# A change to a kernel

A Trainium2 kernel in raw Bass. Each change is traced through the code before it is run; then its result is given, and at the end why.

## The inputs

From the reference program:

~~~python
D_MODEL = 1024
BATCH = 1
SEQ = 256
DEPTH = 2
CHUNK = 64
Q_BLOCK = 128
HEAD_DIM = 64
N_HEADS_DIFF = 4
N_HEADS_SB = 4
N_HEADS_FOX = 4
DIFF_VDIM = 2 * HEAD_DIM
WIDTH_DIFF = N_HEADS_DIFF * DIFF_VDIM
WIDTH_SB = N_HEADS_SB * HEAD_DIM
WIDTH_FOX = N_HEADS_FOX * HEAD_DIM
N_BRANCH = 3
ROPE_THETA = 10000.0
N_EXPERTS = 8
TOP_K = 2
D_FF = 3584
ALPHA = (2 * DEPTH) ** 0.25
BETA = (8 * DEPTH) ** -0.25
N_DENSE = (DEPTH + 1) // 2
N_MOE = DEPTH // 2
SPLIT_SIZES = (
    N_HEADS_DIFF * 2 * HEAD_DIM,
    N_HEADS_DIFF * 2 * HEAD_DIM,
    WIDTH_DIFF,
    WIDTH_SB, WIDTH_SB, WIDTH_SB,
    WIDTH_FOX, WIDTH_FOX, WIDTH_FOX,
    N_HEADS_FOX,
    N_BRANCH * D_MODEL,
)
N_IN = sum(SPLIT_SIZES)
kernel_name = "hybrid_diff_stickbreak_fox_moe_deepnorm"
~~~

The reference program's inputs, by name, type and shape:

~~~text
x: float32 [1, 256, 1024]
ln_in_g: float32 [1024]
ln_in_b: float32 [1024]
w_in: float32 [2, 1024, 6148]
b_forget: float32 [2, 4]
lam_q1: float32 [2, 64]
lam_k1: float32 [2, 64]
lam_q2: float32 [2, 64]
lam_k2: float32 [2, 64]
diff_norm_g: float32 [2, 128]
w_up_diff: float32 [2, 512, 1024]
w_up_sb: float32 [2, 256, 1024]
w_up_fox: float32 [2, 256, 1024]
w_out: float32 [2, 1024, 1024]
ln_mix_g: float32 [2, 1024]
ln_mix_b: float32 [2, 1024]
ln_ffn_g: float32 [2, 1024]
ln_ffn_b: float32 [2, 1024]
w_gate_dense: float32 [1, 1024, 3584]
w_up_dense: float32 [1, 1024, 3584]
w_down_dense: float32 [1, 3584, 1024]
w_router: float32 [1, 1024, 8]
b_router: float32 [1, 8]
w_gate_moe: float32 [1, 8, 1024, 3584]
w_up_moe: float32 [1, 8, 1024, 3584]
w_down_moe: float32 [1, 8, 3584, 1024]
~~~

## The kernel

This version passes the check below. Parts that the changes do not touch are left out, as marked.

~~~python
import math
from collections import namedtuple
from contextlib import ExitStack
import numpy as np
import concourse.bass as bass
from concourse import mybir
F32 = mybir.dt.float32
F32R = mybir.dt.float32r
I32 = mybir.dt.int32
ALU = mybir.AluOpType
ACT = mybir.ActivationFunctionType
AX = mybir.AxisListType.X
P = 128
D = 1024
SEQ = 256
DEPTH = 2
TILES = SEQ // P
KT = D // P
CHUNK = 64
HD = 64
N_EXP = 8
D_FF = 3584
FC = D_FF // 512
# ... lines 24 to 29 stand in the diff
MIX_BASE = [0, MIX_UNITS + ITEM_UNITS]
DENSE_BASE = MIX_UNITS
MOE_BASE = 2 * MIX_UNITS + ITEM_UNITS
U_F, U_GATE, U_UP, U_OUT = 12, 14, 26, 32
SLOTS_A, SLOTS = 7, 16
FIRST_SLOTS = (10, 11, 2, 3, 4, 5, 8, 9, 12, 13, 16, 17, 20, 21, 6, 7, 0, 1, 14, 15, 18, 19)
IN_CAT, IN_UPPER, IN_ACT = 20, 21, 18
RING = tuple(slot for slot in FIRST_SLOTS if slot < SLOTS)
LOOP_SLOTS = 14
HRING, MOE_HRING = 4, 3
KIND = "SSBSSBSS"
POS_RANK = [0, 7, 1, 6, 5, 2, 4, 3]
FIRST_EXPERT = N_EXP - 1
CAP = {"B": 128, "S": 64}
SEQUENCE = [(kind, position) for position, kind in enumerate(KIND)]
STATIC_ITEMS = len(SEQUENCE) - 1
ITEM_AT = [MOE_BASE + ITEM_UNITS * i for i in range(len(SEQUENCE))]
LOOP_BASE = ITEM_AT[STATIC_ITEMS]
LEVELS = 3
OVER, PLACES = 5, LEVELS * N_EXP
POSITIONS = 8 + OVER
Groups = namedtuple("Groups", "width units gate up down")
WHOLE = Groups([1024, 1024, 1024, 512], [4, 4, 4, 2], [0, 8, 20, 32], [4, 12, 24, 34], [16, 28, 36, 40])
SMALL_MIX = 1920
RT = 824
GROUPS = [("diff", 1), ("sb", 1), ("fox", 1), ("diff", 0), ("sb", 0), ("fox", 0)]
BANK = [2, 2, 4, 2, 4, 2]
Q_BLK = {"diff": 0, "sb": 8, "fox": 12}
K_BLK = {"diff": 4, "sb": 10, "fox": 14}
CAT_OFF = {"diff": 0, "sb": 512, "fox": 768}
FREED_BY = [0, 1, 1, 2, 3, 4]
ROUNDS_BEFORE = [0, 2, 4, 6, 7, 8]
ROUNDS = 9
JOB = [(0, 0, 2), (0, 1, 3), (1, 0, 4), (1, 1, 5)]
HEADS_JOB = [(1, 0, 4), (1, 1, 5), (0, 0, 2), (0, 1, 4)]
MERGED_JOB = [(0, 0, 6), (1, 0, 7), (0, 1, 4), (1, 1, 5)]
LATE_JOB = [(0, 0, 4), (0, 1, 5), (1, 0, 6), (1, 1, 7)]
SCATTER_BANKS = (4, 5, 6, 7)
COLS = {}
N_CONST = 0
for _name, _n in (("ident", P), ("tri", TILES * SEQ), ("iota", P), ("iota64", P), ("iota8", N_EXP),
                  ("lower", N_EXP * N_EXP), ("tie", N_EXP), ("posrank", N_EXP), ("caps", PLACES), ("overj", OVER),
                  ("mfox", 256), ("mdiff", 256), ("msb", 256),
                  ("cos", TILES * HD), ("sin", TILES * HD), ("negsel", NF * P)):
    COLS[_name] = (N_CONST, N_CONST + _n)
    N_CONST += _n
PARAM_LOADS = 6
def mix_words(k):
    if U_F <= k < U_GATE:
        return 4 * NF
    return 1024 if U_UP <= k < U_OUT and (k - U_UP) % 3 else 2048
def constants():
    c = np.zeros((P, N_CONST), np.float32)
    def put(name, value):
        a, b = COLS[name]
        c[:, a:b] = np.broadcast_to(value, (P, b - a))
    p = np.arange(P)
    s = np.arange(SEQ)
    put("ident", np.eye(P))
    put("tri", np.concatenate([(p[:, None] + P * k <= s[None, :]) for k in range(TILES)], 1))
    put("iota", p[None, :] + 1)
    put("iota64", p[None, :] % 64 + 1)
    put("iota8", np.arange(N_EXP)[None, :])
    put("lower", np.tril(np.ones((N_EXP, N_EXP)), -1).reshape(1, -1))
    put("tie", np.array([1e6 if e == FIRST_EXPERT else 7.0 - e for e in range(N_EXP)])[None, :])
    put("posrank", np.array(POS_RANK)[None, :])
    put("caps", np.array([CAP[k] + CAP["S"] * i for i in range(LEVELS) for k in KIND])[None, :])
    put("overj", np.arange(OVER)[None, :])
    q, k = p[:, None] + P, np.arange(SEQ)[None, :]
    put("mfox", np.where(k <= q, 0.0, NEG))
    put("mdiff", np.where(k // CHUNK <= q // CHUNK, 0.0, NEG))
    put("msb", np.where(k < q, 0.0, NEG))
    half = HD // 2
    inv = (np.float32(10000.0) ** (-np.arange(half, dtype=np.float32) / np.float32(half))).astype(np.float32)
    ang = (s.astype(np.float32)[:, None] * inv[None, :]).astype(np.float32)
# ... lines 105 to 111 stand in the diff
    def put(k, w, r0, r1, c0, c1):
        part = w[:, r0:r1, c0:c1].reshape(DEPTH, -1, P, c1 - c0).transpose(0, 2, 1, 3)
        stream[:, k, :, 0:mix_words(k)] = part.reshape(DEPTH, P, -1)
    for hk in range(2):
        r = 512 * hk
        for cc in range(6):
            put(2 * cc + hk, w_in, r, r + 512, 512 * cc, 512 * cc + 512)
            put(U_GATE + 2 * cc + hk, w_in, r, r + 512, QKV + NF + 512 * cc, QKV + NF + 512 * cc + 512)
        put(U_F + hk, w_in, r, r + 512, QKV, QKV + NF)
        for cc in range(2):
            put(U_OUT + 2 * hk + cc, w_out, r, r + 512, 512 * cc, 512 * cc + 512)
    for cc in range(2):
        for b, w in enumerate((w_up_diff, w_up_sb, w_up_fox)):
            put(U_UP + 3 * cc + b, w, 0, w.shape[1], 512 * cc, 512 * cc + 512)
    return stream
def item_stream(w_gate, w_up, w_down):
    n = w_gate.shape[0]
    stream = np.empty((n, ITEM_UNITS, P, 2048), w_gate.dtype)
    for f in range(FC):
        k = 6 * f - 2 if f else 0
        for j, w in enumerate((w_gate, w_up)):
            part = w[0, :, 512 * f:512 * f + 512].reshape(2, 4, P, 512).transpose(0, 2, 1, 3)
            stream[0, k + 2 * j:k + 2 * j + 2] = part.reshape(2, P, 2048)
        k = 6 * f + 8 if f < FC - 1 else ITEM_UNITS - 2
        part = w_down[0, 512 * f:512 * f + 512, :].reshape(2, 2, P, D).transpose(0, 2, 1, 3)
        stream[0, k:k + 2] = part.reshape(2, P, 2048)
    w0 = 0
    for g in range(4):
        width, units = WHOLE.width[g], WHOLE.units[g]
        for k, w in ((WHOLE.gate[g], w_gate), (WHOLE.up[g], w_up)):
            part = w[1:, :, w0:w0 + width].reshape(n - 1, units, KT // units, P, width)
# ... lines 143 to 182 left out
def build(nc, x, consts, ln_in, w_mix, b_forget, lam_qk, diff_g,
          ln_mix, ln_ffn, w_router, b_router, w_item, out):
    with ExitStack() as ctx:
        cursor = [18 * 1024]
        def at(name, shape, dt, offset):
            return nc.alloc_sbuf_tensor_at(name, shape, dt, offset=offset)
        def size(shape):
            return (int(np.prod(shape[1:])) * 4 + 31) // 32 * 32
        def place(name, shape, dt=F32):
            offset = cursor[0]
            cursor[0] += size(shape)
            return at(name, shape, dt, offset)
        top = 229344 // 64 * 64
        ring_b_at = top - (SLOTS - SLOTS_A - 1) * 8192
        def place_in_b(slot):
            return 14 - slot + 2 * (slot % 2)
        def ring_at(slot):
            return ring_a_at + slot * 8192 if slot <= SLOTS_A else ring_b_at + place_in_b(slot) * 8192
        ring_a_at = cursor[0]
        cursor[0] += SLOTS_A * 8192
        raw_a = at("raw_a", [P, SLOTS_A + 1, 2048], F32, ring_a_at)
        lo_a = at("lo_a", [P, SLOTS_A + 1, 2048], F32R, ring_a_at)
        w_hi_at = cursor[0]
        w_hi = place("w_hi", [P, HRING, 2048], F32R)
        h = place("h", [P, TILES, D])
        act_at = cursor[0]
        act_hi = place("act_hi", [P, KT, SEQ], F32R)
        act_lo = place("act_lo", [P, KT, SEQ], F32R)
        cat_at = cursor[0]
        cat = place("cat", [P, TILES, D])
        small = place("small", [P, 64])
# ... lines 214 to 220 stand in the diff
        prob_even = place("prob_even", [P, 2048])
        prob_odd = place("prob_odd", [P, 1024])
        gates_at = top - 56 * 1024
        assert cursor[0] <= gates_at, cursor[0]
        cursor[0] = gates_at
        gates = place("gates", [P, TILES, 3, D])
        sb_tmp = place("sb_tmp", [P, 1024])
        wT = place("wT", [P, 2, 4, P])
        v_sb = place("v_sb", [P, TILES, D])
        qkT_at = cursor[0]
        qkT = place("qkT", [P, 16, SEQ])
        assert cursor[0] <= top, cursor[0]
        q_stage = at("q_stage", [P, 2, TILES, 512], F32, p_at)
        ln_gb = at("ln_gb", [P, 2, D], F32, p_at)
        hd_hi = at("hd_hi", [P, KT, SEQ], F32R, qkT_at)
        hd_lo = at("hd_lo", [P, KT, SEQ], F32R, qkT_at + KT * SEQ * 4)
        cursor[0] = gates_at
        d_sig = place("d_sig", [P, TILES, 512])
        d_hid = place("d_hid", [P, TILES, 512])
        dhid_hi = place("dhid_hi", [P, 2, TILES, 4, P], F32R)
        dhid_lo = place("dhid_lo", [P, 2, TILES, 4, P], F32R)
        assert cursor[0] <= gates_at + TILES * 3 * D * 4
        ln_gb_last = at("ln_gb_last", [P, 2, D], F32, ring_at(LAST_PARAMS))
        raw_x = at("raw_x", [P, 2, 2048], F32, w_hi_at + 2 * 8192)
        raw_upper = at("raw_upper", [P, 2048], F32, w_hi_at + 8192)
        raw_cat = at("raw_cat", [P, 2048], F32, cat_at)
        raw_act = at("raw_act", [P, 2, 2048], F32, act_at)
        raw_b = at("raw_b", [P, SLOTS - SLOTS_A - 1, 2048], F32, ring_b_at)
        lo_b = at("lo_b", [P, SLOTS - SLOTS_A - 1, 2048], F32R, ring_b_at)
        x_rt = at("x_rt", [P, KT, SEQ], F32, act_at)
        cursor[0] = act_at
# ... lines 252 to 255 left out
        cursor[0] = shared_at
        rt = place("rt", [P, RT])
        sig_at = cursor[0]
        sig = place("sig", [P, 1024])
        hid_at = cursor[0]
        hid = place("hid", [P, 1024])
        d_at = cursor[0]
        d_hi = place("d_hi", [P, D], F32R)
        d_lo = at("d_lo", [P, D], F32R, hid_at)
        d_end = at("d_end", [P, D], F32, d_at)
        hidT = at("hidT", [P, 6, P], F32, d_at)
        prod = at("prod", [P, 512], F32, sig_at + 512 * 4)
        scat = place("scat", [P, TILES, P], F32R)
        gath = place("gath", [P, TILES, P])
        x_small = at("x_small", [P, KT, 64], F32, cst_at + COLS["tri"][0] * 4)
        assert cursor[0] <= ring_b_at, (cursor[0], ring_b_at)
# ... lines 272 to 282 left out
        def raw_pair(slot):
            if slot >= SLOTS:
                return (raw_act if slot == IN_ACT else raw_x).rearrange("p a n -> p (a n)")
            both = raw_a[:, slot:slot + 2, :] if slot <= SLOTS_A else raw_b[:, place_in_b(slot):place_in_b(slot) + 2, :]
            return both.rearrange("p a n -> p (a n)")
        def w_lo(slot):
            return lo_a[:, slot, :] if slot <= SLOTS_A else lo_b[:, place_in_b(slot), :]
        def w_upper(g):
            return f_hi[:, F_PART[g], :] if g in F_PART else w_hi[:, HI_SLOT[g], :]
        def c(name):
            a, b = COLS[name]
            return cst[:, a:b]
        ident = c("ident")
        iota = c("iota")
        tri = c("tri").rearrange("p (k s) -> p k s", k=TILES)
        used, used_mix = [0], [0]
        sq = sb_tmp[:, 0:512]
        def scratch(n):
            a = used_mix[0]
            used_mix[0] += n
            return small_mix[:, a:a + n]
        def kept(n):
            a = used[0]
            used[0] += n
            return small[:, a:a + n]
        lamq = scratch(DEPTH * 4 * HD).rearrange("p (l m d) -> p l m d", l=DEPTH, m=4)
        diffg = scratch(P)
        bfc = scratch(DEPTH)[0:NF, :]
        diffg2 = scratch(DEPTH * P).rearrange("p (l f) -> p l f", l=DEPTH)
        lam_s = scratch(2)
        lam_e = scratch(2)
        lam = scratch(1)
# ... lines 315 to 320 stand in the diff
        psum_s = scratch(8)
        rsum = scratch(8)
        f_row = scratch(SEQ)[0:NF, :]
        assert used_mix[0] <= SMALL_MIX, used_mix[0]
        b_rt = kept(N_EXP)
        mv = kept(TILES * 2).rearrange("p (t m) -> p t m", t=TILES)
        bst = kept(TILES * 12).rearrange("p (t c m) -> p t c m", t=TILES, c=2)
        rv = kept(4)
        idle = kept(1)
        rr = kept(4)
        rn = kept(4)
        half_sums = kept(TILES * 2)
        minus_mean = kept(TILES)
        spread = kept(TILES)
        tiny = kept(1)
        assert used[0] <= 64, used[0]
        rused = [0]
        def route(n):
            a = rused[0]
            rused[0] += n
            return rt[:, a:a + n]
        def by_tile(n):
            return route(TILES * n).rearrange("p (t e) -> p t e", t=TILES)
        logits = by_tile(N_EXP)
        sel = by_tile(N_EXP)
        oh1 = by_tile(N_EXP)
        oh2 = by_tile(N_EXP)
        ahead = by_tile(N_EXP)
        dd = by_tile(1)
        ee = by_tile(1)
        w1 = by_tile(1)
        w2 = by_tile(1)
# ... lines 353 to 374 left out
        def sem(name):
            return ctx.enter_context(nc.semaphore(name))
        s_raw = [sem(f"raw_loaded_{s}") for s in range(SLOTS_A)]
        s_pair = [sem(f"pair_loaded_{s}") for s in range(SLOTS // 2 + 2)]
        s_in_cat = sem("unit_in_cat_loaded")
        s_in_upper = sem("unit_in_upper_loaded")
        s_last = [sem(f"block_{j}_of_last_unit_loaded") for j in range(2)]
        s_hi = sem("hi_split")
        s_lo = sem("lo_split")
        s_used = sem("unit_used")
        s_cst = sem("const_loaded")
        s_par = sem("params_loaded")
        s_x = [sem(f"x_loaded_{t}") for t in range(TILES)]
        s_id = sem("ident_loaded")
        s_gbf = sem("first_ln_params_loaded")
        s_gb = sem("ln_params_loaded")
        s_gbl = sem("last_ln_params_loaded")
        s_lnd = sem("ln_params_used")
        s_h = sem("h_ready")
        s_tp = sem("transposed")
        s_tph = sem("transposed_hi")
        s_tpl = sem("transposed_lo")
        s_y = sem("first_tile_summed")
        s_rv = sem("variance_ready")
        s_rr = sem("root_ready")
        s_mn = sem("mean_ready")
        s_sq = sem("squares_summed")
        s_idle = sem("one_ready")
        s_lam = sem("lambda_sums")
        s_lame = sem("lambda_exps")
        s_rope = sem("rope_done")
        s_qev = sem("qkv_copied")
        s_qt = sem("qk_transposed")
        s_qte = sem("qk_copied")
        s_fx = sem("forget_logit")
# ... lines 410 to 415 stand in the diff
        s_sbl = sem("sb_log_done")
        s_ei = sem("exp_input")
        s_ex = sem("exp_done")
        s_w = sem("weights_ready")
        s_wt = sem("weights_transposed")
        s_wte = sem("weights_copied")
        s_pv = sem("pv_done")
        s_pve = sem("pv_copied")
        s_rms = sem("rms_done")
        s_gl = sem("gate_logits_copied")
        s_sg = sem("gates_done")
        s_gm = sem("branches_gated")
        s_pch = sem("first_branches_added")
        s_half = sem("first_branches_of_right_half_added")
        s_mrg = sem("merged")
        s_dsig = sem("dense_sigmoid")
        s_dgs = sem("dense_silu")
        s_dhd = sem("dense_hidden")
        s_dtr = sem("dense_hidden_transposed")
        s_dth = sem("dense_hidden_hi")
        s_dtl = sem("dense_hidden_lo")
        s_rta = sem("router_tokens_copied_left")
        s_rtv = sem("router_tokens_copied_right")
        s_lg = sem("router_logits")
        s_rd = sem("router_gap")
        s_re = sem("router_exp")
        s_sel = sem("experts_selected")
        s_rk = sem("ranks_summed")
        s_tab = sem("items_listed")
        s_S = sem("gather_matrix")
        s_ga = sem("tokens_gathered")
# ... lines 447 to 483 left out
        class Item:
            def __init__(self, i, turn=None):
# ... lines 486 to 493 left out
                self.at = ITEM_AT[i]
            def unit(self, k):
                return self.at + k if self.turn is None else self.turn * ITEM_UNITS + (self.at + k)
            def split(self, k):
                return SPLIT_INDEX[self.at + k]
            def arrival(self, k):
                semaphore, n = arrival(self.at + k)
# ... lines 501 to 504 left out
            def hi_slot(self, k):
                return HI_SLOT[self.at + k]
            def hi_free(self, k):
                return HI_BEFORE[self.at + k] + 1
# ... lines 509 to 526 left out
        def scores_of(g):
            m, keys = groups_of(*GROUPS[g])
            half = m * keys // 2
# ... lines 530 to 540 left out
        def _(sp):
# ... lines 542 to 574 left out
            sp.dma_start(cst[:, P:N_CONST], consts[:, P:N_CONST]).then_inc(s_cst, 16)
# ... lines 576 to 622 left out
        def _(pool):
            pool.wait_ge(s_raw[3], 16)
            pool.dma_start(lamq, lam_qk.rearrange("(o l) m d -> o l m d", o=1).to_broadcast([P, DEPTH, 4, HD])).then_inc(s_par, 16)
# ... lines 626 to 642 left out
        def _(act):
            link_count = [0]
            def link(ins):
                link_count[0] += 1
                ins.then_inc(s_ach, 1)
                act.wait_ge(s_ach, link_count[0])
# ... lines 649 to 680 left out
            def mixer(l):
# ... lines 682 to 729 left out
                def exps_first(g):
                    kind, t = GROUPS[g]
                    m, keys = groups_of(kind, t)
                    if kind == "sb":
# ... lines 734 to 736 left out
                        buf = prob(g)[:, 0:m * keys]
# ... lines 738 to 740 left out
                def exps(g):
                    kind, t = GROUPS[g]
                    m, keys = groups_of(kind, t)
                    act.wait_ge(s_ei, l * 6 + (g + 1))
                    buf = prob(g)
                    if kind == "sb":
                        nc.scalar.activation(buf[:, 0:m * keys], sb_tmp[:, 0:m * keys], ACT.Exp).then_inc(s_ex, 1)
                        return
                    for j in range(m):
                        ins = nc.scalar.activation(buf[:, j * keys:(j + 1) * keys], buf[:, j * keys:(j + 1) * keys],
# ... lines 751 to 871 left out
            def item(it, before=None, split_from=0, residual=None):
                def splits(first, last, of=it):
                    for k in range(first, last + 1):
                        if of is None or not of.big:
                            return
                        slot = slot_of(of.at + k)
# ... lines 878 to 973 left out
        def _(dve):
            link_count = [0]
            def link(ins):
                link_count[0] += 1
                ins.then_inc(s_dch, 1)
                dve.wait_ge(s_dch, link_count[0])
            def split(g, n=2048):
                slot = slot_of(g)
                dve.wait_ge(s_hi, SPLIT_INDEX[g] + 1)
                nc.vector.tensor_tensor(w_lo(slot)[:, 0:n], raw(slot)[:, 0:n],
                                        w_upper(g)[:, 0:n].bitcast(F32), ALU.subtract).then_inc(s_lo, 1)
# ... lines 985 to 997 left out
            def normalise(src, t, gb):
# ... lines 999 to 1001 left out
                for cols in halves:
                    ins = nc.vector.scalar_tensor_tensor(h[:, t, cols], src[:, t, cols], mv[:, t, 0:1], gb[:, 0, cols],
                                                         ALU.subtract, ALU.mult)
# ... lines 1005 to 1073 left out
            def transposed_lo(job, hi, lo, steps=range(4), layout=JOB):
                for step in steps:
# ... lines 1076 to 1078 left out
                    nc.vector.tensor_tensor(lo[part], ps[:, bank, :].rearrange("p (k n) -> p k n", k=4),
                                            hi[part].bitcast(F32), ALU.subtract).then_inc(s_tpl, 1)
            def mixer(l):
# ... lines 1082 to 1084 left out
                def rope(cc):
                    dve.wait_ge(s_used, nb + (2 * cc + 2))
                    for t in range(TILES):
                        src = ps[:, 2 * cc + t, :].rearrange("p (m h d) -> p m h d", m=8, h=2)
                        dst = q_stage[:, cc, t, :].rearrange("p (m h d) -> p m h d", m=8, h=2)
                        swp = sb_tmp[:, 512 * (t % 2):512 * (t % 2) + 512].rearrange("p (m h d) -> p m h d", m=8, h=2)
                        def table(name, hh):
                            a = COLS[name][0] + HD * t + HD // 2 * hh
                            return cst[:, a:a + HD // 2].unsqueeze(1).to_broadcast([P, 8, HD // 2])
                        for hh in range(2):
                            nc.vector.tensor_tensor(dst[:, :, hh, :], src[:, :, hh, :], table("cos", hh), ALU.mult)
                            ins = nc.vector.tensor_tensor(swp[:, :, hh, :], src[:, :, 1 - hh, :], table("sin", hh), ALU.mult)
# ... lines 1097 to 1112 left out
                nc.vector.tensor_scalar(f_x, ps[0:NF, 6, 0:SEQ], bfc[:, l:l + 1], None, ALU.add).then_inc(s_fx, 1)
                dve.wait_ge(s_fln, l + 1)
                link(nc.vector.scalar_tensor_tensor(f_l, f_x, 0.0, f_l, ALU.min, ALU.subtract))
                nc.vector.tensor_tensor_scan(f_row, f_l, f_l, 0.0, ALU.add, ALU.min).then_inc(s_Fr, 1)
                dve.wait_ge(s_lame, l + 1)
                link(nc.vector.tensor_tensor(lam, lam_e[:, 0:1], lam_e[:, 1:2], ALU.subtract))
                link(nc.vector.tensor_scalar(neg_lam, lam, LAM_INIT[l], -1.0, ALU.add, ALU.mult))
                def group_first(g):
                    kind, t = GROUPS[g]
                    m, keys = groups_of(kind, t)
                    buf = prob(g)[:, 0:m * keys]
                    b3 = buf.rearrange("p (m k) -> p m k", m=m)
                    mask = c("m" + kind)[:, SEQ - keys:SEQ]
                    mask3 = mask.unsqueeze(1).to_broadcast([P, m, keys])
# ... lines 1127 to 1129 left out
                    def score(j):
                        pos = place_of(g, j)
                        o = pos % (m // 2) * keys
                        return z[:, pos // (m // 2), o:o + keys]
                    dve.wait_ge(s_sc, l * 6 + (g + 1))
                    if kind == "sb":
                        u = sb_tmp[:, 0:m * keys]
# ... lines 1137 to 1144 left out
                        ins = nc.vector.tensor_tensor(halves(u), z, halves(buf), ALU.subtract)
# ... lines 1146 to 1161 left out
                    link(nc.vector.tensor_reduce(negmax[:, 0:m], b3, AX, ALU.max, negate=True))
                    dve.sem_inc(s_ei, 1)
                def group_last(g):
                    kind, t = GROUPS[g]
                    m, keys = groups_of(kind, t)
                    if kind == "sb":
                        return
                    b3 = prob(g)[:, 0:m * keys].rearrange("p (m k) -> p m k", m=m)
                    dve.wait_ge(s_ex, l * 6 + (g + 1))
                    link(nc.vector.reciprocal(rsum[:, 0:m], psum_s[:, 0:m]))
                    if kind == "diff":
                        link(nc.vector.tensor_scalar(rsum[:, 4:8], rsum[:, 4:8], neg_lam, None, ALU.mult))
                    ins = nc.vector.tensor_tensor(b3, b3, rsum[:, 0:m].unsqueeze(2).to_broadcast([P, m, keys]), ALU.mult)
                    if kind == "diff":
                        link(ins)
                        ins = nc.vector.tensor_tensor(b3[:, 0:4, :], b3[:, 0:4, :], b3[:, 4:8, :], ALU.add)
                    ins.then_inc(s_w, 1)
                def rms(g, meanwhile=None):
                    t = GROUPS[g][1]
                    o = cat[:, t, 0:512]
                    o3 = o.rearrange("p (h v) -> p h v", h=4)
                    dve.wait_ge(s_pve, l * 6 + (g + 1))
                    link(nc.vector.tensor_tensor(sq, o, o, ALU.mult))
                    link(nc.vector.tensor_reduce(rv[:, 0:4], sq.rearrange("p (h v) -> p h v", h=4), AX, ALU.add))
                    nc.vector.tensor_scalar(rv[:, 0:4], rv[:, 0:4], 0.25 / P, 0.25e-6, ALU.mult, ALU.add).then_inc(s_rv, 1)
                    if meanwhile:
                        meanwhile()
                    refine(4, rn[:, 0:4])
                    link(nc.vector.tensor_tensor(o3, o3, rn[:, 0:4].unsqueeze(2).to_broadcast([P, 4, P]), ALU.mult))
                    nc.vector.tensor_tensor(o3, o3, diffg.unsqueeze(1).to_broadcast([P, 4, P]), ALU.mult).then_inc(s_rms, 1)
                split(nb + U_GATE + 3)
# ... lines 1193 to 1198 stand in the diff
                    group_first(g)
                    split(nb + U_GATE + 2 * g + 3, words(U_GATE + 2 * g + 3))
                    group_last(g)
                    if g == 4:
                        group_first(5)
                    split(nb + U_GATE + 2 * g + 4, words(U_GATE + 2 * g + 4))
                    if g == 2:
                        rms(0)
                split(nb + U_UP + 1, words(U_UP + 1))
                group_last(5)
                rms(3, lambda: transposed_lo(l * 4 + 1, hd_hi, hd_lo, (0, 1), HEADS_JOB))
                split(nb + U_UP + 2, words(U_UP + 2))
                transposed_lo(l * 4 + 1, hd_hi, hd_lo, (2, 3), HEADS_JOB)
                def gated(cc, b):
                    dve.wait_ge(s_used, nb + (U_UP + 3 * cc + b + 1))
                    for t in range(TILES):
                        dve.wait_ge(s_sg, l * 4 + (2 * cc + t + 1))
                        gate = gates[:, t, b, 512 * cc:512 * cc + 512]
                        ins = nc.vector.tensor_tensor(gate, gate, ps[:, 2 * b + t, :], ALU.mult)
                    ins.then_inc(s_gm, 1)
                for b in range(3):
                    split(nb + U_UP + b + 3, words(U_UP + b + 3))
                    gated(0, b)
                dve.wait_ge(s_gm, l * 6 + 3)
                for t in range(TILES):
                    dve.wait_ge(s_pch, l * 2 + (t + 1))
                    m = cat[:, t, 0:512]
                    nc.vector.tensor_tensor(m, m, gates[:, t, 2, 0:512], ALU.add).then_inc(s_mrg, 1)
                split(nb + U_OUT, words(U_OUT))
                gated(1, 0)
# ... lines 1229 to 1260 left out
            def dense():
# ... lines 1262 to 1273 left out
                def hidden_lo(f):
                    dve.wait_ge(s_dth, f + 1)
                    nc.vector.tensor_tensor(dhid_lo[:, f % 2].rearrange("p t b n -> p t (b n)"), ps[:, 2:4, :],
                                            dhid_hi[:, f % 2].rearrange("p t b n -> p t (b n)").bitcast(F32), ALU.subtract).then_inc(s_dtl, 1)
# ... lines 1278 to 1302 left out
            def copy_down_lo(it):
                for half in range(2):
                    cols = slice(512 * half, 512 * half + 512)
                    dve.wait_ge(s_dA, it.n * 2 + (half + 1))
                    nc.vector.tensor_tensor(d_lo[:, cols], ps[:, 4 + half, :], d_hi[:, cols].bitcast(F32), ALU.subtract).then_inc(s_dV, 1)
# ... lines 1308 to 1315 left out
            def tokens_lo(n, banks):
                for b in range(2):
                    dve.wait_ge(s_xh, n * 2 + (b + 1))
                    nc.vector.tensor_tensor(x_lo[:, 4 * b:4 * b + 4, :], ps[:, banks[b], :].rearrange("p (k n) -> p k n", k=4),
                                            x_hi[:, 4 * b:4 * b + 4, :].bitcast(F32), ALU.subtract).then_inc(s_xl, 1)
# ... lines 1321 to 1328 left out
            def item(it, before=None, split_from=0, lists=None):
                def splits(first, last, of=it):
                    for k in range(first, last + 1):
                        if of is None or not of.big:
                            return
                        slot = slot_of(of.at + k)
                        parts = WHOLE_UNIT if k else UNIT_PIECES
                        for piece, cols in enumerate(parts):
                            dve.wait_ge(s_hi, of.split(k) + 2 - len(parts) + piece)
                            nc.vector.tensor_tensor(w_lo(slot)[:, cols], raw(slot)[:, cols], w_hi[:, of.hi_slot(k), cols].bitcast(F32),
                                                    ALU.subtract).then_inc(s_lo, 1)
# ... lines 1340 to 1357 left out
                def hidden_lo(g):
                    if it.big:
                        n = it.of.width[g] // P
                        dve.wait_ge(s_th, it.n * 4 + (g + 1))
                        nc.vector.tensor_tensor(hid_lo[:, 0:n, :].rearrange("p b n -> p (b n)"),
                                                sums(6, n * P),
                                                hid_hi[:, 0:n, :].rearrange("p b n -> p (b n)").bitcast(F32), ALU.subtract).then_inc(s_tl, 1)
# ... lines 1365 to 1386 left out
                hidden_lo(0)
                dve.wait_ge(s_sT, it.n + 1)
                gather_matrix(column(item_rk, it.next_col()), it.x_big())
                if not it.big:
                    dve.wait_ge(s_sTe, it.n + 1)
                    nc.vector.memset(ps[64:128, 4, :], 0.0)
                    nc.vector.memset(ps[0:64, 5, :], 0.0).then_inc(s_zr, 1)
                splits_to(6)
                gate_silu(1)
                splits_to(7)
                if lists and lists[3]:
                    lists[3]()
                splits_to(8)
                hidden(1)
                splits_to(9)
                if lists and lists[4]:
                    lists[4]()
                splits_to(10)
                hidden_lo(1)
                splits_to(11)
                gate_silu(2)
                splits_to(12)
                hidden(2)
                splits_to(13)
                hidden_lo(2)
                splits_to(14)
                gate_silu(3)
                splits_to(15)
                hidden(3)
                splits_to(16)
                hidden_lo(3)
# ... lines 1418 to 1423 stand in the diff
                cols = slice(512 * piece, 512 * piece + 512)
                dve.wait_ge(s_hi, piece + 1)
                nc.vector.tensor_tensor(w_lo(slot_of(0))[:, cols], raw(slot_of(0))[:, cols],
                                        w_upper(0)[:, cols].bitcast(F32), ALU.subtract).then_inc(s_lo, 1)
            def first_normalise(t):
                halves = [slice(0, 512), slice(512, 1024)]
                for cols in halves:
                    ins = nc.vector.scalar_tensor_tensor(h[:, t, cols], h[:, t, cols], mv[:, t, 0:1], ln_gb[:, 0, cols],
                                                         ALU.subtract, ALU.mult)
                link(ins)
                for cols in halves:
                    nc.vector.scalar_tensor_tensor(h[:, t, cols], h[:, t, cols], rn[:, t:t + 1], ln_gb[:, 1, cols],
                                                   ALU.mult, ALU.add).then_inc(s_h, 1)
            for t in range(TILES):
                dve.wait_ge(s_x[t], 16)
                for b in range(2):
                    statistics(h, t, b)
                link(nc.vector.bn_aggr(mv[:, t, :], bst[:, t].rearrange("p c m -> p (c m)")))
            nc.vector.tensor_scalar(rv[:, 0:TILES], mv[:, :, 1], 1e-5, 0.25, ALU.add, ALU.mult).then_inc(s_rv, 1)
            refine(TILES, rn[:, 0:TILES])
            dve.wait_ge(s_gbf, 16)
            first_normalise(0)
            transposed_lo(0, act_hi, act_lo, (0,))
            first_split(0)
            first_split(1)
            transposed_lo(0, act_hi, act_lo, (1,))
            first_split(2)
            first_split(3)
            first_normalise(1)
            transposed_lo(0, act_hi, act_lo, (2,))
            split(1)
            transposed_lo(0, act_hi, act_lo, (3,))
            dve.wait_ge(s_h, norm_done(0, TILES - 1, 1))
            dve.sem_inc(s_lnd, 1)
            split(2)
            dve.wait_ge(s_cst, 16)
            mixer(0)
            dense()
            mixer(1)
            nc.vector.memset(tab, 0.0)
            nc.vector.tensor_copy(vals[:, 4, :], c("iota8"))
            e16 = [P, TILES, N_EXP]
            e88 = [P, N_EXP, N_EXP]
            e288 = [P, TILES, N_EXP, N_EXP]
            def wide(a):
                return a.to_broadcast(e16)
            dve.wait_ge(s_lg, 1)
            link(nc.vector.tensor_tensor(logits, ps[:, 0:TILES, 0:N_EXP], b_rt.unsqueeze(1).to_broadcast(e16), ALU.add))
            other, own = logits.unsqueeze(2).to_broadcast(e288), logits.unsqueeze(3).to_broadcast(e288)
            lower = c("lower").rearrange("p (a b) -> p a b", a=N_EXP).unsqueeze(1).to_broadcast(e288)
            nc.vector.tensor_tensor(pair_gt, other, own, ALU.is_gt)
            link(nc.vector.tensor_tensor(pair_eq, other, own, ALU.is_equal))
            link(nc.vector.tensor_tensor(pair_eq, pair_eq, lower, ALU.mult))
            link(nc.vector.tensor_tensor(pair_gt, pair_gt, pair_eq, ALU.add))
            link(nc.vector.tensor_reduce(ahead, pair_gt, AX, ALU.add))
            link(nc.vector.tensor_scalar(sel, ahead, 1.5, None, ALU.is_lt))
            dve.sem_inc(s_sel, 1)
            link(nc.vector.tensor_scalar(oh1, ahead, 0.0, None, ALU.is_equal))
            link(nc.vector.tensor_tensor(oh2, sel, oh1, ALU.subtract))
            link(nc.vector.tensor_tensor(ahead, oh2, oh1, ALU.subtract))
            link(nc.vector.tensor_tensor(ahead, ahead, logits, ALU.mult))
            nc.vector.tensor_reduce(dd.rearrange("p t e -> p (t e)"), ahead, AX, ALU.add).then_inc(s_rd, 1)
            dve.wait_ge(s_rk, 1)
            link(nc.vector.tensor_tensor(rkm, ps[:, 6, 0:TILES * N_EXP].rearrange("p (t e) -> p t e", t=TILES), sel, ALU.mult))
            gather_matrix(lambda t: rkm[:, t, FIRST_EXPERT:FIRST_EXPERT + 1], False)
            link(nc.vector.tensor_copy(cnt, ps[:, 7, 0:N_EXP]))
            def positions():
                link(nc.vector.scalar_tensor_tensor(key, cnt, 8.0, c("tie"), ALU.mult, ALU.add))
                pair = prod[:, 0:64].rearrange("p (a b) -> p a b", a=N_EXP)
# ... lines 1493 to 1523 left out
            def overflow():
# ... lines 1525 to 1528 left out
                nc.vector.tensor_tensor(halves[:, 0:2], item_rk[:, :, 0:N_EXP].unsqueeze(2).to_broadcast([P, 2, LEVELS, N_EXP]),
                                        caps.unsqueeze(1).to_broadcast([P, 2, LEVELS, N_EXP]), ALU.subtract)
                link(nc.vector.tensor_copy(halves[:, 2:5], tab[:, 2:5, 0:N_EXP].unsqueeze(2).to_broadcast([P, 3, LEVELS, N_EXP])))
                link(nc.vector.tensor_tensor_scan(inc, ov2, ov2, 0.0, ALU.add, ALU.max))
                link(nc.vector.tensor_tensor(exc, inc, ov2, ALU.subtract))
# ... lines 1534 to 1580 left out
        def _(pe):
            def product(dst, xh, xl, wh, wl, start, stop):
                nc.tensor.matmul(dst, xh, wh, start=start, stop=False)
                nc.tensor.matmul(dst, xh, wl, start=False, stop=False)
                return nc.tensor.matmul(dst, xl, wh, start=False, stop=stop)
# ... lines 1586 to 1648 left out
            def mixer(l):
# ... lines 1650 to 1659 left out
                def unit_pair(cc, parts_of):
                    g = nb + 2 * cc
                    pe.wait_ge(s_lo, SPLIT_INDEX[g + 1] + 1)
                    for c0, t, bank, o in parts_of:
                        for kt in range(KT):
                            wh, wl = parts(g + kt // 4)
                            a = kt % 4 * 512 + c0
                            dst = ps[:, bank, o:o + 256]
                            if t is None:
                                ins = product(dst, wh[:, a:a + P], wl[:, a:a + P], act_hi[:, kt, :], act_lo[:, kt, :],
                                              kt == 0, kt == KT - 1)
                            else:
                                ins = product(dst, act_hi[:, kt, t * P:t * P + P], act_lo[:, kt, t * P:t * P + P],
# ... lines 1673 to 1681 left out
                    if cc in (4, 5):
                        pe.wait_ge(s_qev, l * 4 + (cc - 3))
                    b = 2 * (cc % 2)
                    turned = [(P * k, None, b + k // 2, 256 * (k % 2)) for k in range(4)]
                    if 0 < cc < 3:
                        for hk in range(2):
                            unit(nb + 2 * cc + hk, (b, b + 1), range(4 * hk, 4 * hk + 4), 512, act_hi, act_lo, hk == 0, hk == 1)
                    elif cc == 3:
                        unit_pair(cc, turned)
                    elif cc == 4:
                        unit_pair(cc, [(0, t, b, 256 * t) for t in range(TILES)] + turned[2:])
                    elif cc == 5:
                        unit_pair(cc, turned[:2] + [(256, t, b + 1, 256 * t) for t in range(TILES)])
                    if cc in (1, 2):
                        qk_transposes(cc - 1)
                for hk in range(2):
                    g = nb + U_F + hk
                    pe.wait_ge(s_lo, SPLIT_INDEX[g] + 1)
                    wh, wl = parts(g)
                    for j in range(4):
                        kt = 4 * hk + j
                        ins = product(ps[0:NF, 6, 0:SEQ], wh[:, NF * j:NF * j + NF], wl[:, NF * j:NF * j + NF],
                                      act_hi[:, kt, :], act_lo[:, kt, :], kt == 0, kt == KT - 1)
                    ins.then_inc(s_used, 1)
                def scores(g):
                    kind, t = GROUPS[g]
                    m, keys = groups_of(kind, t)
                    if g == 0:
                        pe.wait_ge(s_qte, l * 2 + 2)
                        pe.wait_ge(s_qev, l * 4 + 4)
# ... lines 1712 to 1718 stand in the diff
                        o = pos % (m // 2) * keys
                        return z[:, pos // (m // 2), o:o + keys]
                    for blk in range(m // 2):
                        for j in (2 * blk, 2 * blk + 1):
                            r = HD * (j % 2)
                            q = qkT[r:r + HD, Q_BLK[kind] + blk, t * P:t * P + P]
                            k = qkT[r:r + HD, K_BLK[kind] + blk, 0:keys]
# ... lines 1726 to 1733 stand in the diff
                    m, keys = groups_of(kind, t)
                    buf = prob(g)
                    if kind == "sb":
                        pe.wait_ge(s_ex, l * 6 + (g + 1))
                    else:
                        pe.wait_ge(s_w, l * 4 + {0: 1, 2: 2, 3: 3, 5: 4}[g])
                    if g == 0:
                        pe.wait_ge(s_Fc, l + 1)
                    else:
                        pe.wait_ge(s_pve, l * 6 + (g if t else g - 1))
                    for r in range(t + 1):
                        for hh in range(4):
                            o = (hh if kind == "diff" else place_of(g, hh)) * keys + r * P
                            ins = nc.tensor.transpose(ps[:, turned_bank(g, r), hh * P:hh * P + P], buf[:, o:o + P], ident)
                        ins.then_inc(s_wt, 1)
                def heads(g):
                    kind, t = GROUPS[g]
                    pe.wait_ge(s_wte, l * ROUNDS + (ROUNDS_BEFORE[g] + t + 1))
                    width = P if kind == "diff" else HD
                    for hh in range(4):
                        for r in range(t + 1):
                            v0 = CAT_OFF[kind] + hh * width
                            ins = nc.tensor.matmul(ps[:, heads_bank(g), hh * width:(hh + 1) * width],
                                                   wT[:, turned_bank(g, r) - 6, hh, :],
                                                   v_sb[:, r, v0:v0 + width], start=(r == 0), stop=(r == t))
                    ins.then_inc(s_pv, 1)
                def gate_unit(g, hk):
                    unit(nb + U_GATE + 2 * g + hk, (0, 1), range(4 * hk, 4 * hk + 4), 512, act_hi, act_lo, hk == 0, hk == 1)
                pe.wait_ge(s_qev, l * 4 + 3)
                gate_unit(0, 0)
                scores(0)
                gate_unit(0, 1)
                pe.wait_ge(s_Fr, l + 1)
                for t in range(TILES):
                    ins = nc.tensor.transpose(ps[:, 7, NF * t:NF * t + NF], f_row[:, t * P:t * P + P], ident[0:NF, 0:NF])
# ... lines 1769 to 1913 left out
            def item(it, before=None):
                def project(g, first, bank, second_half=None):
                    units, width = it.of.units[g], it.of.width[g]
                    n, cols = KT // units, min(512, width)
                    for u in range(units):
# ... lines 1919 to 1921 left out
                        slot = slot_of(it.at + k)
# ... lines 1923 to 1948 left out
                def down(g, units=None):
# ... lines 1950 to 1955 left out
                    for u in units or range(it.of.units[g]):
                        k = it.of.down[g] + u
                        slot = slot_of(it.at + k)
# ... lines 1959 to 2063 left out
def kernel(**inputs):
# ... lines 2065 to 2069 left out
    sent = {
# ... lines 2071 to 2075 left out
        "lam_qk": _np.stack([a["lam_q1"], a["lam_k1"], a["lam_q2"], a["lam_k2"]], axis=1),
        "diff_g": a["diff_norm_g"],
        "ln_mix": _np.stack([a["ln_mix_g"], a["ln_mix_b"]], axis=1),
        "ln_ffn": _np.stack([a["ln_ffn_g"], a["ln_ffn_b"]], axis=1),
# ... lines 2080 to 2091 left out
    args.append(nc.dram_tensor("out_h", (1, SEQ, D), F32, kind="ExternalOutput").ap())
# ... lines 2093 to 2095 left out
~~~

## The check

Each version is built for the chip and then run in the instruction-level simulator with its race detector on. The run must end, and the outputs must be finite and agree with the reference within bounds. A version can fail by a data race, a semaphore race, a deadlock, NaN or inf, wrong values, a read of memory that it has not written, or a refusal by the build. The simulator fills memory that was never written with NaN and refuses most reads of bytes that still belong to an earlier tile. The race detector takes semaphore waits and drains, with what follows from them, as order. Queue order serves between TensorE's matmuls and transposes, except in the row-tile case below; on another engine it does not order a compute instruction's write after an earlier compute instruction's read, whatever the distance. It also counts as data races, when nothing orders them, two engines on one PSUM bank and 32-partition quadrant, reads included; two matmuls from different row tiles of one tiling mode into one bank and quadrant; and two Pool instructions in which different Q7 cores both read or both write the same 16 partitions, the cores being counted from each operand's start partition. A wait on an engine's compute instruction covers its earlier compute instructions. Most reads of SBUF or PSUM bytes last written under another tensor's name are refused, padding included.

## Change 1, to the kernel above

~~~diff
--- before.py
+++ after.py
@@ -24,6 +24,7 @@
 ALPHA = (2 * DEPTH) ** 0.25
 QKV = 3072
 NF = 4
+LO_ROW = 32
 NEG = -1e30
 LAM_INIT = [0.8 - 0.6 * math.exp(-0.3 * l) for l in range(DEPTH)]
 MIX_UNITS, ITEM_UNITS = 36, 42
@@ -105,7 +106,8 @@
     cos, sin = np.cos(ang), np.sin(ang)
     put("cos", np.concatenate([np.tile(cos[P * t:P * t + P], (1, 2)) for t in range(TILES)], 1))
     put("sin", np.concatenate([np.concatenate([-sin[P * t:P * t + P], sin[P * t:P * t + P]], 1) for t in range(TILES)], 1))
-    put("negsel", np.repeat(-np.eye(P, NF), P, axis=1))
+    both = np.eye(P, NF) + np.eye(P, NF, -LO_ROW)
+    put("negsel", np.repeat(-both, P, axis=1))
     return c
 def mixer_stream(w_in, w_up_diff, w_up_sb, w_up_fox, w_out):
     stream = np.zeros((DEPTH, MIX_UNITS, P, 2048), w_in.dtype)
@@ -214,7 +216,10 @@
         f_hi = place("f_hi", [P, 2, 4 * NF], F32R)
         cst_at = cursor[0]
         cst = place("cst", [P, N_CONST])
+        a, b = COLS["negsel"]
+        negsel = at("negsel", [P, b - a], F32R, cst_at + a * 4)
         shared_at = (cst_at + COLS["mfox"][0] * 4 + 31) // 32 * 32
+        small_mix_at = cursor[0]
         small_mix = place("small_mix", [P, SMALL_MIX])
         p_at = cursor[0]
         ln_at = p_at
@@ -315,6 +320,7 @@
         lprod = scratch(2 * HD).rearrange("p (m d) -> p m d", m=2)
         neg_lam = scratch(1)
         f_x = scratch(SEQ)[0:NF, :]
+        f_pair = at("f_pair", [P, SEQ], F32R, small_mix_at + used_mix[0] * 4)
         f_l = scratch(SEQ)[0:NF, :]
         f_col = scratch(8).rearrange("p (t m) -> p t m", t=TILES)
         negmax = scratch(8)
@@ -410,6 +416,7 @@
         s_fln = sem("forget_softplus")
         s_F = sem("forget_sums_turned")
         s_Fr = sem("forget_sums")
+        s_Fp = sem("forget_sums_in_parts")
         s_Fc = sem("forget_col_copied")
         s_sc = sem("scores_done")
         s_scr = sem("scores_read")
@@ -1193,6 +1200,8 @@
                 group_first(0)
                 dve.wait_ge(s_F, l + 1)
                 nc.vector.tensor_copy(f_col, ps[:, 7, 0:TILES * NF].rearrange("p (t f) -> p t f", t=TILES)).then_inc(s_Fc, 1)
+                link(nc.vector.tensor_copy(f_pair[0:NF, :], f_row))
+                nc.vector.tensor_tensor(f_pair[LO_ROW:LO_ROW + NF, :], f_row, f_pair[0:NF, :].bitcast(F32), ALU.subtract).then_inc(s_Fp, 1)
                 group_last(0)
                 split(nb + U_GATE + 4)
                 for g in range(1, 5):
@@ -1418,6 +1427,7 @@
                 if it.x_big():
                     tokens_lo(it.n + 1, it.next_banks())
                     splits(0, 2, it.next_split())
+            nc.vector.memset(f_pair[0:2 * LO_ROW, :].bitcast(F32), 0.0)
             nc.vector.memset(tiny, 0.25e-5)
             nc.vector.memset(idle, 1.0).then_inc(s_idle, 1)
             def first_split(piece):
@@ -1712,7 +1722,7 @@
                     else:
                         pe.wait_ge(s_scr, l * 6 + FREED_BY[g])
                     if kind == "fox" and g == 2:
-                        pe.wait_ge(s_Fr, l + 1)
+                        pe.wait_ge(s_Fp, l + 1)
                     z = scores_of(g)
                     def dst(j):
                         pos = place_of(g, j)
@@ -1726,8 +1736,8 @@
                             ins = nc.tensor.matmul(dst(j), q, k, start=True, stop=kind != "fox")
                         if kind == "fox":
                             for j in (2 * blk, 2 * blk + 1):
-                                a = COLS["negsel"][0] + j * P
-                                ins = nc.tensor.matmul(dst(j), cst[0:NF, a:a + P], f_row[:, 0:keys], start=False, stop=True)
+                                ins = nc.tensor.matmul(dst(j), negsel[0:LO_ROW + NF, j * P:j * P + P], f_pair[0:LO_ROW + NF, 0:keys],
+                                                       start=False, stop=True)
                     ins.then_inc(s_sc, 1)
                 def turn_weights(g):
                     kind, t = GROUPS[g]
~~~

### Trace

1. The diff, in order.
 - `LO_ROW = 32`: a new constant.
 - `negsel` constant: ones at rows 0..3 and, through `np.eye(P, NF, -LO_ROW)`, at rows 32..35, negated and repeated over 4 x 128 columns.
 - `negsel = at(...)`: a new F32R tensor name over the `negsel` columns of `cst`; `small_mix_at` records an address.
 - `f_pair = at(...)`: a new F32R [128, 256] name over the columns that the next `scratch` gives to `f_l`.
 - `s_Fp`: a new semaphore.
 - VectorE `mixer`: a copy of `f_row` into `f_pair[0:4]`, then a subtraction into `f_pair[32:36]`, which increments `s_Fp`.
 - VectorE start: a memset of `f_pair[0:64]`.
 - TensorE `scores(2)`: waits on `s_Fp` in place of `s_Fr`.
 - TensorE fox matmul: K goes from 4 to 36, and the operands become `negsel` and `f_pair`.

2. The constant. `np.eye(P, NF, -32)` has ones where row = column + 32, so column j holds rows j and 32 + j. After the repeat, columns 128j..128j+127 hold -1 at rows j and 32+j. The product over 36 rows is -(hi_j + lo_j) on each output partition, which is minus the forget sum of head j. `COLS` still allots `NF * P` = 512 columns. The arithmetic is right.

3. Address of `f_pair`. Scratch words before it: lamq 512, diffg 128, bfc 2, diffg2 256, lam_s 2, lam_e 2, lam 1, lprod 128, neg_lam 1, f_x 256, in all 1288. Byte offset is 5152, a multiple of 32, and the 256 words equal those of `f_l`. No neighbouring scratch word is covered, and no space is added.

4. Does `f_l` collide with `f_pair`? The sums run `link(...scalar_tensor_tensor(f_l, f_x, 0.0, f_l...))`, then the scan from `f_l` to `f_row` with `s_Fr`. The next two instructions are linked (`lam`, `neg_lam`), and a wait on an engine's compute instruction covers its earlier compute instructions, so the scan has finished before `f_pair[0:4]` is written. `f_l` occupies rows 0..3 only; rows 4..31 keep the memset zeros under the name `f_pair`, and rows 32..35 are rewritten. In layer 1 `f_l` is written anew under `small_mix` before `f_pair[0:4]` replaces it, so each name is written before its own reads. The ScalarE line that writes `f_l` is left out.

5. The two VectorE additions. `link(nc.vector.tensor_copy(f_pair[0:NF, :], f_row))` waits for itself, so the subtraction reads a finished high part. Both of its inputs start at partition 0, hence one quadrant, as the Trainium skill on VectorE asks; the output starts at 32, a quadrant boundary. The second is the last writer, and `s_Fp` reaches 1 in layer 0 and 2 in layer 1, matching `pe.wait_ge(s_Fp, l + 1)`. The memset precedes it on the same engine with many linked instructions between.

6. Can moving the wait from `s_Fr` to `s_Fp` deadlock? VectorE reaches `s_Fp` after `group_first(0)` and `wait_ge(s_F, l + 1)`. The printed `s_F` work on TensorE follows `gate_unit(0, 1)` and `wait_ge(s_Fr, l + 1)`, with no dependence on `scores(2)` in printed lines. The exact place of `scores(2)` is left out. The old order also needed `group_first(0)` to free score space for later groups. No cycle appears.

7. Who writes the bytes that `negsel` reads? The printed load is `sp.dma_start(cst[:, P:N_CONST], consts[:, P:N_CONST])`, and `negsel` is the last entry of `COLS`, so its columns lie inside that transfer. The name of the written tensor is `cst`. The diff adds no write to `negsel`, and the unchanged left-out lines cannot name a tensor that did not exist before. The new matmul reads `negsel[0:LO_ROW + NF, j * P:j * P + P]`.

8. Does that break the check? The check refuses most reads of bytes last written under another tensor's name. `negsel` is a separate `alloc_sbuf_tensor_at` over `cst` bytes, not a slice or `.bitcast` of `cst`. Elsewhere the printed code changes a tensor's dtype by `.bitcast(F32)` under the same name, as in `hi[part].bitcast(F32)`. The values are plain -1 and 0, but the name is wrong. The first such read comes in layer 0, `scores(2)`, blk 0, j = 0: certain on every schedule.

9. Row tiles of the new matmul. For odd j the score matmul uses `r = HD * (j % 2)` = 64, rows 64..127: a 64-row tile at row 64. The forget matmul writes the same `dst(j)` from rows 0..35. Formerly K was 4, a 32-row tile; 36 rows need a 64-row tile at row 0. For j = 1 the two matmuls therefore write one bank and all quadrants from row tiles 64 and 0, with no wait between them.

10. Is that ordered? The Trainium skill on PSUM says that different row tiles may not access one bank at a time and that software must synchronise them; the check likewise withholds queue order across row tiles of one tiling mode. With 36 rows rounded up to 64 the modes agree, so a bank race on j = 1 follows. It lies after the first read of `negsel`: j = 0 comes first in `for j in (2 * blk, 2 * blk + 1)`, and its own score matmul also starts at row 0.

11. Operand rules. Both operands are F32R, with K = 36 on both and at most 256 columns out. `f_pair` gets rounded data from VectorE writes. Whether the builder also objects to F32R bytes supplied by an F32 load or by the bitcast memset, the Trainium skill does not say; no verdict rests on it.

12. Weighing. Two faults stand: the read of `negsel` bytes written only as `cst`, and the row-tile race at j = 1. The first is met at j = 0 of the first fox group, one matmul before the second. The forecast is a refused read of another tensor's bytes, with the PSUM race as the nearest alternative.

Verdict before the run: it reads memory that it has not written, or goes out of bounds (chance of passing: 5 in 100).

### Result

The version was refused by the build.

~~~text
AssertionError: SBUF tensor negsel_59 offset=149844 not aligned to 32
  line 2103, in kernel: build(nc, *args)
  line 220, in build: negsel = at("negsel", [P, b - a], F32R, cst_at + a * 4)
  line 190, in at: return nc.alloc_sbuf_tensor_at(name, shape, dt, offset=offset)
~~~

## Trying a fix

`at("negsel", ...)` asks for byte 149844, 20 past a multiple of 32. `cst_at` is aligned; the column start is not. The widths before `negsel` sum to 2037 words, or 8148 bytes, and only `overj`, with `OVER` = 5, is no multiple of 8. The new `negsel = at(...)` line made that start a tensor address. `f_pair` is aligned at 5152 bytes into `small_mix`. Three unused columns before `mfox` align `negsel` while `shared_at` stays put. The build stopped before the faults of steps 8 to 10, so the patch mends them too: VectorE writes `negsel` under its own name, and the forget matmul takes 128 rows, since 36 shares the 64-row mode with odd heads. `f_pair` then needs written, finite values in every row; zeros are written as F32R.

~~~diff
--- before.py
+++ after.py
@@ -71,4 +71,5 @@
 for _name, _n in (("ident", P), ("tri", TILES * SEQ), ("iota", P), ("iota64", P), ("iota8", N_EXP),
                   ("lower", N_EXP * N_EXP), ("tie", N_EXP), ("posrank", N_EXP), ("caps", PLACES), ("overj", OVER),
+                  ("gap", -OVER % 8),
                   ("mfox", 256), ("mdiff", 256), ("msb", 256),
                   ("cos", TILES * HD), ("sin", TILES * HD), ("negsel", NF * P)):
@@ -1428,5 +1429,4 @@
                     tokens_lo(it.n + 1, it.next_banks())
                     splits(0, 2, it.next_split())
-            nc.vector.memset(f_pair[0:2 * LO_ROW, :].bitcast(F32), 0.0)
             nc.vector.memset(tiny, 0.25e-5)
             nc.vector.memset(idle, 1.0).then_inc(s_idle, 1)
@@ -1468,4 +1468,6 @@
             split(2)
             dve.wait_ge(s_cst, 16)
+            nc.vector.tensor_copy(negsel[:, :], c("negsel"))
+            nc.vector.tensor_tensor(f_pair[:, :], tri[:, 0, :], tri[:, 0, :], ALU.subtract)
             mixer(0)
             dense()
@@ -1737,5 +1739,5 @@
                         if kind == "fox":
                             for j in (2 * blk, 2 * blk + 1):
-                                ins = nc.tensor.matmul(dst(j), negsel[0:LO_ROW + NF, j * P:j * P + P], f_pair[0:LO_ROW + NF, 0:keys],
+                                ins = nc.tensor.matmul(dst(j), negsel[:, j * P:j * P + P], f_pair[:, 0:keys],
                                                        start=False, stop=True)
                     ins.then_inc(s_sc, 1)
~~~

`negsel` starts 8160 bytes into `cst`, a multiple of 32, and 2552 columns fill the 10208 bytes that 2549 already took, so no space is added. The in-place copy follows the pattern of `w_lo` over `raw`; `s_Fp` covers it. A 128-row tile shares no tiling mode with the 64-row score matmuls. The zeros precede `f_l` in both layers. Remaining risks are left-out uses of these columns and the mixing of F32 with F32R in one sum. Chance of passing: 77 in 100.

The patched version passed the check.

The run confirms that `("gap", -OVER % 8)` cures the refusal and that the whole patch passes the check; the patched version was not run on a chip. The `negsel` copy, the F32R zeros and the 128-row matmul were not tested alone, so the run does not prove each one needed. The matmul gives up the 36-row form, and the zeros now wait for `s_cst`. The padding could also stand directly before `negsel`.

## Why change 1 failed

The rule that decides the case comes from the message: as this kernel calls it, the allocator takes an SBUF tensor only at an offset that is a multiple of 32. The Trainium skill on SBUF asks that an operand start at a multiple of its element size, which this offset meets for a 4-byte type, so the allocator is stricter than that. Before the change the columns were a mere slice of `cst`, and a slice needs no such start.

On a chip. The build refuses this version, so no program exists and nothing reaches a chip.

The trace in hindsight. Step 3 divided the offset of `f_pair` by 32, but no step did so for the other new tensor. Step 7 looked at the writer of `negsel` and step 11 at dtypes; both took `cst_at + a * 4` as a legal address. The printed `size` rounds to 32 bytes, and `shared_at` rounds up another `COLS` offset, so the neighbouring code showed the need.

Step 8 called the read under a foreign name certain and step 12 forecast it, but the build ended before any instruction was issued. Neither that read nor the row-tile race of steps 9 and 10 was ever run. In the patched version the first is gone because VectorE writes those bytes as `negsel`, and the second because the forget matmul takes all 128 rows and so leaves the 64-row tiling mode.

To carry over. When a change places an SBUF tensor through `alloc_sbuf_tensor_at`, test its byte offset against 32. For a tensor over a slice of a packed table, sum the widths of the entries before it to get that offset.
